# A change to a kernel

A Trainium2 kernel in Tile. Each change is traced through the code before it is run; then its result is given, and at the end why.

## The inputs

From the reference program:

~~~python
D_MODEL = 1024
BATCH = 1
SEQ = 1024
DEPTH = 1
D_MIX = D_MODEL
D_POOL = D_MIX // 2
POOL_WINDOWS = (2, 4, 8, 16)
N_POOL_GROUPS = len(POOL_WINDOWS)
POOL_GROUP = D_POOL // N_POOL_GROUPS
HEAD_DIM = 64
D_ATTN = D_MIX - D_POOL
N_HEADS = D_ATTN // HEAD_DIM
N_KV_HEADS = 2
GQA_GROUP = N_HEADS // N_KV_HEADS
D_KV = N_KV_HEADS * HEAD_DIM
WINDOW = 128
BLOCK = 128
IN_WIDTHS = (D_POOL, D_POOL, D_ATTN, D_KV, D_KV, D_ATTN)
D_IN = sum(IN_WIDTHS)
EPS = 1e-6
NEG_INF = -1e30
CHUNK = 64
Q_BLOCK = 128
H_FOX = 8
H_CHK = 8
W_FOX = H_FOX * HEAD_DIM
W_CHK = H_CHK * HEAD_DIM
LEFT_CHUNKS = 8
MAX_REL = 128
N_REL = 2 * MAX_REL + 1
N_BRANCH = 2
D_FF = 4 * D_MODEL
NEG = -1e30
N_IN = 3 * W_FOX + H_FOX + 3 * W_CHK + N_BRANCH * D_MODEL
SPLITS = tuple(np.cumsum([W_FOX, W_FOX, W_FOX, H_FOX, W_CHK, W_CHK, W_CHK]).tolist())
_drawn_inputs = setup_inputs
def setup_inputs(seed=0):
    out = dict(first_inputs(seed))
    for name, value in second_inputs(seed + 1).items():
        if name != "x":
            out[name + "_2"] = value
    return out
def setup_inputs(seed=0):
    import zlib
    import numpy as np
    out = dict(_drawn_inputs(seed))
    spreads = {}
    factors = {'attn_sinks': 5.432,
     'norm1_2': 8.0,
     'rel_bias_2': 3.264,
     'norm2_2': 3.597,
     'final_norm_2': 2.673}
    for name, (base, spread) in spreads.items():
        noise = np.random.default_rng([zlib.crc32(name.encode()), seed]).standard_normal(out[name].shape)
        drawn = base * np.exp(spread * noise) if base else spread * noise
        out[name] = __import__('jax').numpy.asarray(drawn.astype(out[name].dtype))
    for name, factor in factors.items():
        out[name] = (out[name] * factor).astype(out[name].dtype)
    return out
~~~

## The kernel

This version passes the check below. Parts that the changes do not touch are left out, as marked.

~~~python
import heapq
import math
from collections import deque
from contextlib import ExitStack
import concourse.bass as bass
import concourse.tile as tile
from concourse import mybir
from concourse.masks import make_identity
from concourse._compat import with_exitstack
F32 = mybir.dt.float32
F32R = mybir.dt.float32r
I32 = mybir.dt.int32
# ... lines 13 to 22 left out
class Emit:
# ... lines 24 to 28 left out
        self.sp = pool("row", 6)
        self.st = pool("stat", 12)
        self.mmp = pool("mm", 2, space=PSUM)
        self.ssp = pool("ss", 1, space=PSUM)
        self.tp = pool("tp", 2, space=PSUM)
# ... lines 34 to 40 left out
    def at(self, dt, fn, tag=None):
        self.seq += 1
        heapq.heappush(self.heap, (self.t + dt, self.seq, fn, tag))
        if tag is not None:
            self.pending[tag] = (self.t + dt, self.seq)
    def _pop(self):
        _, q, fn, tag = heapq.heappop(self.heap)
# ... lines 48 to 50 left out
    def need(self, tag):
        while tag in self.pending:
            self._pop()
    def flush(self):
        while self.heap:
            self._pop()
# ... lines 57 to 62 left out
    def u(self, dt=F32, name="u"):
        return self.up.tile([128, 512], dt, name=name, tag="u")
    def row(self, name="r"):
        return self.sp.tile([128, 1040], F32, name=name, tag="r")
    def stat(self, n=4, name="st"):
        return self.st.tile([128, 8], F32, name=name, tag="st")
    def mmt(self):
        self.turn += 1
        if self.wide:
            pool, tag = ((self.mmp, "mm"), (self.op, "O"), (self.tp, "T"))[self.turn % 3]
            return pool.tile([128, 512], F32, name="mm" + tag, tag=tag)
        if self.dense and self.turn % 2:
            return self.op.tile([128, 512], F32, name="mmo", tag="O")
        return self.mmp.tile([128, 512], F32, name="mm", tag="mm")
    def mm(self, out, lhsT, rhs, start, stop, skip=False):
        self.nc.tensor.matmul(out=out, lhsT=lhsT, rhs=rhs, start=start, stop=stop, skip_group_check=skip)
        n = rhs.shape[-1]
        self.pe(max(106.0, n / 2.4 + 3))
# ... lines 81 to 85 left out
    def lo(self, out, in0, hi, eng=None):
        (eng or self.nc.vector).tensor_tensor(out=out, in0=in0, in1=hi.bitcast(F32), op=ALU.subtract)
    def rstd(self, ss, n=1):
        p = self.nc.gpsimd
        y = self.stat(name="ry")[:, 0:n]
        p.tensor_scalar(out=y, in0=ss, scalar1=1.0 / D, scalar2=EPS, op0=ALU.mult, op1=ALU.add)
        p.tensor_tensor(out=y, in0=y, in1=self.mhalf[:, 0:n], op=ALU.pow)
        return y
class Weights:
    def __init__(self, e):
        self.e, self.specs, self.raw, self.parts = e, [], {}, {}
# ... lines 97 to 99 left out
        self.goal, self.next, self.gap = -1, 0.0, 2300.0
# ... lines 101 to 107 left out
        tiles = []
        for src, k in self.specs[i][1]:
# ... lines 110 to 112 left out
        self.raw[i] = tiles
# ... lines 114 to 133 left out
    def get(self, name, ahead=None, half=0):
# ... lines 135 to 138 left out
    def pop(self, name):
        return self.parts.pop(name)
class Stream:
    def __init__(self, e, gap):
        self.e, self.steps, self.pos, self.goal, self.next, self.gap = e, [], 0, 0, 0.0, gap
        self.mark = {}
        e.streams.append(self)
    def add(self, fn, key=None):
# ... lines 147 to 157 left out
    def need(self, key, ahead):
        i = self.mark[key]
        while self.pos < i:
            self._one()
        self.goal = max(self.goal, i + ahead)
class Filler:
# ... lines 164 to 168 left out
    def step(self):
        while True:
            if self.cur is None:
                if not self.items:
                    return None
                key, _, fn, *ready = self.items[0]
                if ready and not ready[0]():
                    return None
                self.items.popleft()
                self.cur = (key, fn())
            try:
                d = next(self.cur[1])
                self.left -= d
                return d
            except StopIteration:
                self.done.add(self.cur[0])
                self.cur = None
# ... lines 186 to 200 left out
    for _ in gen:
        pass
class Group:
    def __init__(self, e, kind, h, G, needs=()):
        self.e, self.kind, self.h, self.G, self.needs = e, kind, h, G, needs
        self.qs = list(range(4 * G, 4 * G + 4))
# ... lines 207 to 212 left out
        if kind == "swa":
            banks = [(0, 2), (1, 3)] if G == 0 else [(4, 6), (3, 5, 7)]
        elif G == 0:
            banks = [(0,), (1, 3), (2,)]
        elif kind == "fox":
            banks = [(0,), (1,), (2,), (3,), (4,), (5, 7), (6,)]
        else:
            banks = [(3,), (4,), (2, 0), (5, 7), (1, 6)]
        self.banks = []
        for bank in banks:
# ... lines 223 to 228 left out
        self.tiles = [self.qs[0:2], self.qs[2:4]] if pair else [[i] for i in self.qs]
# ... lines 230 to 234 left out
def block_kernel(ctx: ExitStack, tc: tile.TileContext, a: dict):
    e = Emit(ctx, tc, a)
    nc = e.nc
    W = Weights(e)
    ctx.enter_context(tc.manual_schedule())
    V, ACT, POOL, SY = nc.vector, nc.scalar, nc.gpsimd, nc.sync
    x_d, out_d = a["x"][0], a["out"][0]
# ... lines 242 to 256 left out
    for ch in range(2):
# ... lines 258 to 282 left out
    for ch in range(2):
# ... lines 284 to 288 left out
        eng.dma_start(out=r[:, 0:D], in_=x_d[t * 128:(t + 1) * 128, :])
        return r
    gains = cp.tile([128, 3, 8], F32, name="gains")
    def load_gain(i, n):
        SY.dma_start(out=gains[:, i], in_=a[n][0].rearrange("(k p) -> p k", p=128))
# ... lines 294 to 315 left out
        SY.dma_start(out=sinks, in_=a["attn_sinks"].to_broadcast([128, 8]))
        SY.dma_start(out=dist, in_=a["c_dist"])
        SY.dma_start(out=ratio, in_=a["c_ratio"])
        SY.dma_start(out=pscale, in_=a["pool_scale"][0].rearrange("(k p) -> p k", p=128))
        SY.dma_start(out=fb[:, 0:8], in_=a["forget_bias_2"].to_broadcast([128, 8]))
# ... lines 321 to 324 left out
        POOL.affine_select(out=tri, in_=ones, pattern=[[1, 128]], compare_op=ALU.is_ge, fill=0.0, base=0, channel_multiplier=-1)
        V.tensor_scalar(out=pscale, in0=pscale, scalar1=0.5, scalar2=None, op0=ALU.mult)
        V.tensor_scalar(out=nsinks, in0=sinks, scalar1=-1.0, scalar2=None, op0=ALU.mult)
# ... lines 328 to 334 left out
            ps = e.tp.tile([128, 512], F32, name="tp", tag="T")
# ... lines 336 to 341 left out
            def f(ps=ps, h=h, l=l, g=g):
                V.scalar_tensor_tensor(out=l, in0=ps, scalar=g, in1=h.bitcast(F32), op0=ALU.mult, op1=ALU.subtract)
# ... lines 344 to 346 left out
        for half in range(2):
            for k in range(KT):
                del hT[key, half, k]
    def g_T(name, half, key, evac, pop=False, ahead=None):
        parts = W.get(name, ahead, half)
        ps = e.mmt()
        for k in range(KT):
            wh, wl = parts[k // 4]
# ... lines 355 to 366 left out
        yield from g_T(name, 1, key, evac, pop=True)
# ... lines 368 to 375 left out
    def split(src, key=None, dt=0.0, store=None, eng=None):
        h, l = e.u(F32R, "sh"), e.u(F32R, "sl")
        e.at(dt, lambda: e.hi(h, src))
        e.at(dt + 600, lambda: e.lo(l, src, h, eng), key)
        return h, l
# ... lines 381 to 391 left out
                def f(q=q, r=r, hi_r=hi_r, lo_r=lo_r, sc=scales[j]):
                    V.scalar_tensor_tensor(out=q[lo_r], in0=ps[r], scalar=sc, in1=q[hi_r].bitcast(F32),
                                           op0=ALU.mult, op1=ALU.subtract)
# ... lines 395 to 419 left out
            def f(kh=kh, kl=kl, r=r, j=j):
                ACT.copy(kh[64:128], ps[r])
                V.tensor_tensor(out=kl[0:64], in0=ps[r], in1=kh[0:64].bitcast(F32), op=ALU.subtract)
# ... lines 423 to 428 left out
    def v_finish1(half):
        ps = e.tp.tile([128, 512], F32, name="tp", tag="T")
# ... lines 431 to 433 left out
        for j in range(2):
            v = e.u(F32R, "v")
            vv = v.rearrange("p (a d) -> p a d", d=128)
            src = ps[:, j * 256:(j + 1) * 256].rearrange("p (a d) -> p a d", d=64)
            ACT.copy(vv[:, :, 0:64], src)
            def f(vv=vv, src=src):
                V.tensor_tensor(out=vv[:, :, 64:128], in0=src, in1=vv[:, :, 0:64].bitcast(F32), op=ALU.subtract)
# ... lines 441 to 445 left out
    def g_V(kind, g, t, last):
        name = f"v{kind[0] if kind == 'chk' else 'a'}{g}"
        parts = W.get(name)
        half, c = t // 4, slice((t % 4) * 128, (t % 4) * 128 + 128)
        ps = e.mmt()
        for k in range(KT):
            wh, wl = parts[k // 2]
# ... lines 453 to 463 left out
        src = ps[:, 0:256].rearrange("p (a d) -> p a d", d=64)
        ACT.copy(vv[:, :, 0:64], src)
        def f():
            V.tensor_tensor(out=vv[:, :, 64:128], in0=src, in1=vv[:, :, 0:64].bitcast(F32), op=ALU.subtract)
# ... lines 468 to 483 left out
        POOL.affine_select(out=d[:, w - 128:w], in_=d[:, w - 128:w], pattern=[[-1, 128]], compare_op=ALU.is_ge,
                           fill=NEG, base=0, channel_multiplier=1)
# ... lines 486 to 488 left out
    def att_A(g, n):
        ps = e.ssp.tile([128, 1024], F32, name="S", tag="S")
        todo = [att_S(g, i, ps, 512 * (i % 2) if g.pair else 0) for i in g.tiles[n]]
        t = 100
        for w, f1, f2, f3, i in todo:
# ... lines 494 to 496 left out
            t3 = t + w * 0.83 + 400
# ... lines 498 to 500 left out
    def att_S(g, i, ps, off):
# ... lines 502 to 514 left out
        for half in range(2):
            lo, hi = max(k0, 512 * half), min(k1, 512 * half + 512)
# ... lines 517 to 523 left out
        src = ps[:, k0 + off:k1 + off]
# ... lines 525 to 543 left out
        def f1():
            V.tensor_tensor_reduce(out=d[:, 0:w], in0=src, in1=b, op0=ALU.add, op1=ALU.min,
                                   scale=sc, scalar=3e38, accum_out=nm)
            if kind == "swa":
                V.tensor_tensor(out=nm, in0=nm, in1=nsinks[:, h:h + 1], op=ALU.min)
# ... lines 549 to 568 left out
        for kb, qs, o in entries:
# ... lines 570 to 580 left out
        ps = e.tp.tile([128, 512], F32, name="tp", tag="T")
        entries, w = g.banks[n]
        for kb, qs, o in entries:
# ... lines 584 to 597 left out
    def o_done(g):
# ... lines 599 to 602 left out
        dst = OT[kind, p, G]
        tmp = e.u(name="otmp")
        O = g.O
        def f1():
            ACT.copy(tmp[0:64], O[64:128])
# ... lines 608 to 665 left out
    def transpose_quarter(half, qd, xs, gi, key):
        c = slice(256 * qd, 256 * qd + 256)
        bank = {}
        def some(kk, js):
            if kk not in bank:
                bank[kk] = (e.tp if kk % 2 else e.op).tile([128, 512], F32, name="tq", tag="T" if kk % 2 else "O")
# ... lines 672 to 676 left out
        for kk in range(4):
            some(kk, (0,))
        yield 872.0
        for kk in range(4):
            some(kk, (1,))
            ps = bank[kk]
            for k2 in range(2):
# ... lines 684 to 688 left out
                src = ps[:, 256 * k2:256 * k2 + 256]
                ACT.activation(h[:, c], src, AF.Copy, scale=g)
                def f(h=h, l=l, g=g, src=src):
                    V.scalar_tensor_tensor(out=l[:, c], in0=src, scalar=g, in1=h[:, c].bitcast(F32),
                                           op0=ALU.mult, op1=ALU.subtract)
                e.at(300, f, (key, half, k) if qd else (key, half, k, 0))
            yield 436.0
    def g_Tq(name, half, qd, key, ps):
        parts = W.get(name)
        c2 = slice(256 * qd, 256 * qd + 256)
        for k in range(KT):
            wh, wl = parts[k // 4]
# ... lines 701 to 707 left out
    def interleave(main, side, start, every):
        side, n = side(), 0
        for _ in main:
            t = start()
            if side is not None and t is not None and e.t >= t:
                n += 1
                if n % every == 0:
                    try:
                        next(side)
                    except StopIteration:
                        side = None
        if side is not None:
            run(side)
# ... lines 721 to 738 left out
    for _ in range(2):
        next(kq)
    prep_scale(r2, 0, 2, V)
    for _ in range(3):
# ... lines 743 to 751 left out
    for _ in range(4):
# ... lines 753 to 760 left out
    for _ in range(2):
# ... lines 762 to 775 left out
        SY.dma_start(out=r.rearrange("p (g f) -> p g f", g=4), in_=a["pool_w"][0].rearrange("g p f -> p g f"))
# ... lines 777 to 791 left out
    def pool_sums(g):
        src = ut.pop(g)
# ... lines 794 to 800 left out
        V.tensor_tensor(out=cur[:, 16:32], in0=cur[:, 16:32], in1=ratio[:, 16 * g:16 * g + 16], op=ALU.mult)
        V.scalar_tensor_tensor(out=cur[:, 16:1040], in0=cur[:, 16:1040], scalar=1.0 / w, in1=src[:, 16:1040],
                               op0=ALU.mult, op1=ALU.subtract)
        for half in range(2):
# ... lines 805 to 808 left out
        for half in halves:
# ... lines 810 to 812 left out
            ps = e.tp.tile([128, 512], F32, name="tp", tag="T")
# ... lines 814 to 820 left out
            def f(ps=ps, sg=sg, y=y):
                V.scalar_tensor_tensor(out=y, in0=ps, scalar=pscale[:, g:g + 1], in1=sg, op0=ALU.mult, op1=ALU.mult)
# ... lines 823 to 852 left out
    def n_group(ps, lhs, half, t, wparts, kts, ch=None):
        c = slice((t % 4) * 128, (t % 4) * 128 + 128)
        n = len(kts)
        for i, k in enumerate(kts):
            h, l = lhs[k, half]
            wh, wl = wparts[k]
# ... lines 859 to 864 left out
        SY.dma_start(out=gpost[j], in_=a["norm_post"][:, 512 * j:512 * j + 512].to_broadcast([128, 512]))
    y0, ssy = {}, {}
    wo_order = [4, 5, 6, 0, 1, 2, 7, 3]
    def out1(ch, ts):
        if ch not in wo:
            wo.clear()
            wp = wo[ch] = {}
            for j in range(4):
                parts = W.get(f"wo{ch}{j}", 3 - j)
# ... lines 874 to 896 left out
    def out1_evac(ch, t, ps):
# ... lines 898 to 901 left out
        ss = ssy[t]
# ... lines 903 to 909 left out
        def f1():
            POOL.tensor_tensor(out=ss[:, 2:3], in0=ss[:, 0:1], in1=ss[:, 1:2], op=ALU.add)
            r = e.rstd(ss[:, 2:3])
            for j in range(2):
                V.scalar_tensor_tensor(out=xt[j], in0=ys[j], scalar=r, in1=xt[j], op0=ALU.mult, op1=ALU.add)
# ... lines 915 to 953 left out
        SY.dma_start(out=r[:, 0:64].rearrange("p (k f) -> p k f", k=8),
                     in_=w_in2[:, 1536:1544].rearrange("(k p) f -> p k f", p=128))
# ... lines 956 to 969 left out
        ps = e.mmt()
# ... lines 971 to 981 left out
    def decay():
        fps = e.tp.tile([128, 512], F32, name="tp", tag="T")
# ... lines 984 to 989 left out
        part = lambda i: w[:, 64 * i:64 * i + 64]
# ... lines 991 to 993 left out
        def f1():
            V.tensor_tensor(out=three(f), in0=fv[:, :, 0:8], in1=three(t), op=ALU.add)
            V.tensor_tensor(out=f, in0=f, in1=fb, op=ALU.add)
            ACT.activation(t, f, AF.Abs)
            ACT.activation(t, t, AF.Exp, scale=-1.0)
# ... lines 999 to 1008 left out
        def f4():
            cps = e.tp.tile([128, 512], F32, name="tp", tag="T")
            nc.tensor.matmul(out=cps[:, 0:64], lhsT=tri, rhs=f, start=True, stop=False)
            nc.tensor.matmul(out=cps[:, 0:64], lhsT=ones, rhs=x, start=False, stop=True)
            cT[0] = cp.tile([128, 64], F32, name="cT")
            V.tensor_copy(cT[0], cps[:, 0:64])
            ft["p"] = cps
# ... lines 1016 to 1027 left out
    def cb_load(h):
        cb[h] = [e.u(name="cb") for _ in range(2)]
        cv = a["c_d"].rearrange("(t h) p -> h t p", h=8)
        for j in range(2):
            SY.dma_start(out=cb[h][j].rearrange("p (t c) -> p t c", c=128),
# ... lines 1033 to 1039 left out
    interleave(chain(g_f(0), *(g_V("fox", 0, t, False) for t in range(4)), g_T("ka0", 0, "h1", k_evac2("fox", 0)),
# ... lines 1041 to 1045 left out
    for _ in range(6):
# ... lines 1047 to 1049 left out
    def bias_setup():
        r = e.row("rb")
        SY.dma_start(out=r[0:8, 127:383], in_=a["rel_rev"][:, 0:256])
        V.tensor_copy(r[0:8, 0:127], r[0:8, 127:128].to_broadcast([8, 127]))
        SY.dma_start(out=a["e_d"], in_=r[0:8, 0:383])
        for h in range(8):
            SY.dma_start(out=a["k_d"][h].rearrange("(q c) -> q c", c=383), in_=a["e_d"][h:h + 1, :].to_broadcast([128, 383]))
    def bias_load(h):
        b = e.row("bias")
        SY.dma_start(out=b[:, 384:640],
                     in_=a["k_d"][h, 127:127 + 382 * 128].rearrange("(q c) -> q c", c=382)[:, 0:256])
        bias_of[h] = b
        e.at(4000, lambda: (
            V.tensor_copy(b[:, 0:384], b[:, 384:385].to_broadcast([128, 384])),
            POOL.memset(b[64:128, 0:64], NEG),
            POOL.memset(b[0:64, 576:640], NEG),
        ), ("bias", h))
    def g_evac(n):
        def evac(ps, half):
            g = e.u(name="g")
            ACT.activation(g, ps, AF.Tanh, scale=0.5)
            e.at(700, lambda: SY.dma_start(out=a["g_d"][n, half], in_=g), ("g", n, half))
        return evac
    ob = {}
    def pair_done2(kind, p, G, o):
        if kind == "fox":
            SY.dma_start(out=a["o_d"][p, G], in_=o)
        else:
            ob[p, G] = split(o, ("o", 4 + p, G), 600.0)
# ... lines 1079 to 1089 left out
    for name, c, kd in fill2:
        kind = "fox" if name[1:2] == "a" else "chk"
        if kd == "g":
            items.append((name, 10400.0, lambda name=name: unit(name, "h1", g_evac(int(name[1:])))))
        elif kd == "v":
            items.append((name, 20900.0, lambda name=name, kind=kind: unit_V(kind, int(name[2:]))))
        else:
            p = int(name[2:])
            items.append((name, 10400.0, lambda name=name, kind=kind, p=p, kd=kd: unit(name, "h1", ev[kd](kind, p))))
    groups = []
    for kind, l in (("fox", "a"), ("chk", "c")):
        for p in range(4):
            for j in range(2):
                for G in range(2):
# ... lines 1104 to 1106 left out
                    groups.append(Group(e, kind, 2 * p + j, G, nd))
    fl = Filler(items)
    e.need("decay")
    bias_setup()
    base_A = att_A
    def att_A_chk(g, j):
        if g.kind == "chk" and j == 0:
# ... lines 1114 to 1117 left out
            e.need(("bias", g.h))
# ... lines 1119 to 1125 left out
    def oa_load(p, G):
        orow[p, G] = e.u(name="oa")
        SY.dma_start(out=orow[p, G], in_=a["o_d"][p, G])
    def o_split():
        for half in range(2):
            for p in range(4):
                e.at(4000 + 2000 * (4 * half + p), lambda half=half, p=p: oT.__setitem__(
                    (p, half), split(orow.pop((p, half)), ("o", p, half))), ("os", p, half))
# ... lines 1134 to 1136 left out
    while fl.step() is not None:
        pass
    e.flush()
    drop_h("h1")
    for half in range(2):
# ... lines 1142 to 1145 left out
    def g_load(j):
        for half in range(2):
            for b in range(2):
                gt[b, j, half] = e.u(name="gl")
                SY.dma_start(out=gt[b, j, half], in_=a["g_d"][8 * b + j, half])
    def merge():
        g_load(0)
        for j in range(8):
            if j < 7:
                g_load(j + 1)
            parts = W.get(f"ab{j}", 1 if j < 5 else 4)
            for half in range(2):
                ps2 = []
                for b in range(2):
                    ps = e.mmt()
                    wh, wl = parts[b]
                    for k in range(4):
                        c = slice(k * 128, k * 128 + 128)
                        e.need(("o", 4 * b + k, half))
                        h, l = oT[4 * b + k, half]
                        e.mm(ps, wh[:, c], h, k == 0, False)
                        e.mm(ps, wh[:, c], l, False, False)
                        e.mm(ps, wl[:, c], h, False, k == 3)
                        yield 650.0
                    g = gt.pop((b, j, half))
                    e.at(50, lambda ps=ps, g=g: V.scalar_tensor_tensor(out=g, in0=g, scalar=1.0, in1=ps,
                                                                       op0=ALU.add, op1=ALU.mult))
                    ps2.append(g)
                ga, gb = ps2
                e.at(800, lambda ga=ga, gb=gb: V.tensor_tensor(out=ga, in0=ga, in1=gb, op=ALU.add))
                mT[j, half] = split(ga, ("m", j, half), 1600.0)
            W.pop(f"ab{j}")
    run(merge())
# ... lines 1179 to 1185 stand in the diff
    def out2(ch):
        wp = {}
        for t in range(2):
            x2_load(ch, t)
        for j in range(4):
            parts = W.get(f"wp{ch}{j}", 3 - j)
            wp[2 * j], wp[2 * j + 1] = parts
            W.pop(f"wp{ch}{j}")
        base = W.index[f"wp{ch}3"]
        for t in range(8):
# ... lines 1196 to 1204 stand in the diff
            yield from n_group(ps, mT, t // 4, t, wp, range(8))
            out2_evac(ch, t, ps)
            if t == 3 and ch == 1:
                for k in range(8):
                    del mT[k, 0]
    def out2_evac(ch, t, ps):
        xt = x2[t, ch]
        if ch == 0:
            ss2[t] = e.stat(name="ss2")
        ss = ss2[t]
        e.at(50, lambda: V.scalar_tensor_tensor(out=xt, in0=ps, scalar=0.5, in1=xt, op0=ALU.mult, op1=ALU.add))
        e.at(800, lambda: sumsq(xt, ss[:, ch:ch + 1]))
        if ch == 1:
            def f3():
                POOL.tensor_tensor(out=ss[:, 2:3], in0=ss[:, 0:1], in1=ss[:, 1:2], op=ALU.add)
                r = e.rstd(ss[:, 2:3])
                xs = e.row("xs")
# ... lines 1222 to 1229 stand in the diff
        def __init__(self):
# ... lines 1231 to 1237 stand in the diff
            self.loads.append(fn)
        def step(self, fn, *keys, mark=None):
            n = max([self.req[-1] if self.req else 0] + [self.of.get(k, 0) for k in keys])
            self.req.append(n)
# ... lines 1242 to 1248 stand in the diff
                self.loads[self.loaded]()
# ... lines 1250 to 1264 stand in the diff
                    self.raw[dst] = e.u(name="cb")
                eng.tensor_tensor(out=self.raw[dst], in0=self.raw[x], in1=self.raw[y], op=op)
            self.step(f, x, y)
    F = Feed()
    ADD, SUB = ALU.add, ALU.subtract
    N0 = 3
    for q in range(16):
        def ld(q=q):
            for n, c in (("b1", 2 * q), ("b2", 2 * q + 1)):
                for s in range(2):
                    r = e.u(name="wr")
                    SY.dma_start(out=r.rearrange("p (k f) -> p k f", k=4),
                                 in_=w_up[s * 512:(s + 1) * 512, c * 128:(c + 1) * 128].rearrange("(k p) f -> p k f", p=128))
                    F.raw[q, n, s] = r
# ... lines 1279 to 1350 stand in the diff
        HA[key, k] = (h, l)
        e.at(dt, lambda: e.hi(h, r))
        e.at(dt + 650, lambda: e.lo(l, r, h, eng), ("A", key, k))
    def tr4(half, k):
        ps = e.tp.tile([128, 512], F32, name="tp", tag="T")
        for j in range(4):
            e.tr(ps[:, j * 128:(j + 1) * 128], xs2[4 * half + j][:, k * 128:(k + 1) * 128], ident)
        return ps
    def prep0():
        for t in range(4):
            e.need(("xs2", t))
        for k in range(KT):
# ... lines 1363 to 1423 stand in the diff
        qs = range(N0)
        st = {}
        def keep(n, q, ps):
            st[n, q] = e.u(name="pk")
            ACT.copy(st[n, q], ps)
        for q in qs:
            ps = e.mmt()
            yield from prod(ps, q, 1, True, 6)
            e.at(50, lambda q=q, ps=ps: keep(1, q, ps), ("keep", q))
            e.need(("keep", q))
            yield from prod(ps, q, 2, False, 6)
            e.at(50, lambda q=q, ps=ps: c11(q, ps))
        for i in (4, 5):
            for q in qs:
                ps = e.mmt()
                yield from prod(ps, q, i, True, 8)
                e.at(50, lambda q=q, ps=ps, i=i: keep(i, q, ps))
        for q in qs:
            ps = e.mmt()
            yield from prod(ps, q, 6)
            e.at(50, lambda q=q, ps=ps: vadd(st[1, q], ps, st[1, q]))
        for q in qs:
            ps = e.mmt()
            yield from prod(ps, q, 7)
# ... lines 1448 to 1457 stand in the diff
            ps = e.mmt()
            yield from prod(ps, q, 3)
# ... lines 1460 to 1466 stand in the diff
        X = e.mmt()
        yield from prod(X, q, 1)
        def k1():
            st["u2"] = e.u(name="pk")
            ACT.copy(st["u2"], X)
        e.at(50, k1, ("k1", q))
        Y = e.mmt()
        yield from prod(Y, q, 6)
        e.need(("k1", q))
        e.at(50, lambda: vadd(st["u2"], Y, st["u2"]), ("u2", q))
        yield from prod(X, q, 2, False)
        e.at(50, lambda: c11(q, X))
        Z = e.mmt()
        yield from prod(Z, q, 7)
        def k3():
            st["u3"] = e.u(name="u3")
            vadd(st["u3"], Z, st["u2"])
        e.at(50, k3)
        Vb = e.mmt()
        yield from prod(Vb, q, 5)
# ... lines 1487 to 1609 stand in the diff
        "forget_bias_2", "w_branch_a_2", "w_branch_b_2", "w_out_2", "norm2_2", "w_up_2",
        "w_down_2", "final_norm_2"]
def kernel(**inputs):
    import numpy as np
    import concourse.bacc as _bacc
    import concourse.tile as _tile
    from concourse import mybir as _mybir
    from concourse.bass_utils import run_bass_kernel_spmd as _run
# ... lines 1618 to 1626 left out
    a = {n: nc.dram_tensor(f"in_{n}", v.shape, _mybir.dt.from_np(v.dtype), kind="ExternalInput").ap()
         for n, v in arrays.items()}
    a["out"] = nc.dram_tensor("out_0", (1, S, D), F32, kind="ExternalOutput").ap()
    for n, shape in (("x1_d", (S, D)), ("g_d", (16, 2, 128, 512)), ("o_d", (4, 2, 128, 512)), ("c_d", (64, 128)),
                     ("e_d", (8, 383)), ("k_d", (8, 128 * 383))):
        a[n] = nc.dram_tensor(n, shape, F32).ap()
# ... lines 1633 to 1636 left out
~~~

## The check

Each version is built for the chip and then run in the instruction-level simulator with its race detector on. The run must end, and the outputs must be finite and agree with the reference within bounds. A version can fail by a data race, a semaphore race, a deadlock, NaN or inf, wrong values, a read of memory that it has not written, or a refusal by the build. The simulator fills memory that was never written with NaN and refuses most reads of bytes that still belong to an earlier tile. Tile gives a tile its slot at its first write; tiles of one tag take their slots in the order in which the code first writes them, while other ready work may be reordered; a deadlock over slots is found when the kernel is built.

## Change 1, to the kernel above

~~~diff
--- before.py
+++ after.py
@@ -1179,7 +1179,7 @@
     oT.clear()
     x2, ss2, xs2, xs2_t = {}, {}, {}, {}
     x2_d = nc.dram_tensor("x2_d", (S, D), F32).ap()
-    hid_d = nc.dram_tensor("hid_d", (32, 2, 128, 512), F32).ap()
+    hid_d = nc.dram_tensor("hid_d", (16, 8, 128, 512), F32).ap()
     def x2_load(ch, t):
         x2[t, ch] = e.u(name="x2")
         SY.dma_start(out=x2[t, ch], in_=a["x1_d"][t * 128:(t + 1) * 128, ch * 512:(ch + 1) * 512])
@@ -1196,9 +1196,9 @@
             if t + 2 < 8:
                 x2_load(ch, t + 2)
             W.want(0, base + min(5, (t + 1) // 2 + 1), base + min(4 if ch == 0 else 3, (t + 2) // 2))
-            if ch == 1 and t >= 4:
-                F.load(3 * (t - 4) // 2, 3 * (t - 3) // 2)
-                F.ahead(max(0, t - 4) * 2)
+            if ch == 1 and t >= 3:
+                F.load(0, t - 2)
+                F.ahead(6 * min(N0, t - 3))
             for k in range(8):
                 e.need(("m", k, t // 4))
             ps = e.mmt()
@@ -1222,8 +1222,10 @@
                 for j in range(2):
                     V.tensor_scalar(out=xs[:, 512 * j:512 * j + 512], in0=x2[t, j], scalar1=r, scalar2=None, op0=ALU.mult)
                 xs2[t] = xs
-                for j in range(2):
-                    SY.dma_start(out=x2_d[t * 128:(t + 1) * 128, 512 * j:512 * j + 512], in_=x2.pop((t, j)))
+                def f4():
+                    for j in range(2):
+                        SY.dma_start(out=x2_d[t * 128:(t + 1) * 128, 512 * j:512 * j + 512], in_=x2.pop((t, j)))
+                e.at(2500, f4)
             e.at(1700, f3, ("xs2", t))
             xs2_t[t] = e.t + 4500
     class Feed:
@@ -1231,7 +1233,7 @@
             self.s = Stream(e, 1500.0)
             self.raw, self.parts = {}, {}
             self.loads, self.loaded, self.n_lo = [], 0, 0
-            self.req, self.look, self.of = [], 11, {}
+            self.req, self.look, self.of, self.late = [], 11, {}, []
         def source(self, fn, *keys):
             for k in keys:
                 self.of[k] = len(self.loads) + 1
@@ -1242,7 +1244,10 @@
             i = len(self.req) - 1
             def f():
                 self.load(0, self.req[min(i + self.look, len(self.req) - 1)])
+                n = len(self.late)
                 fn()
+                for _ in range(n):
+                    self.late.pop(0)()
             self.s.add(f, mark)
         def load(self, lo, hi):
             while self.loaded < min(hi, len(self.loads)):
@@ -1250,15 +1255,23 @@
                 self.loaded += 1
         def ahead(self, n):
             self.s.goal = max(self.s.goal, n)
-        def split(self, src, dst, last, cyc):
+        def split(self, src, dst, last, on_dve=0):
             def f():
                 r = self.raw.pop(src) if last else self.raw[src]
                 h, l = e.u(F32R, "fh"), e.u(F32R, "fl")
                 e.hi(h, r)
                 self.n_lo += 1
-                e.lo(l, r, h, V if self.n_lo % 7 in cyc else POOL)
+                eng = V if self.n_lo * on_dve % 14 < on_dve else POOL
+                self.late.append(lambda: e.lo(l, r, h, eng))
                 self.parts[dst] = (h, l)
             self.step(f, src, mark=dst)
+        def flush(self, n=0):
+            while len(self.late) > n:
+                self.late.pop(0)()
+        def take(self, key, ahead):
+            self.s.need(key, ahead)
+            self.flush()
+            return self.parts.pop(key)
         def comb(self, dst, x, y, op, eng=V):
             def f():
                 if dst not in self.raw:
@@ -1279,72 +1292,66 @@
         F.source(ld, *((q, n, i) for n in ("b1", "b2") for i in range(2)))
     B11, B21, B12, B22 = ("b1", 0), ("b1", 1), ("b2", 0), ("b2", 1)
     def up_steps(qs):
-        sp = lambda q, b, i, last: F.split((q, *b), (q, i), last, ())
+        sp = lambda q, b, i, last: F.split((q, *b), (q, i), last)
         cm = lambda q, d, x, y: F.comb((q, *d), (q, *x), (q, *y), SUB)
         T3 = ("t3", 0)
         if len(qs) > 1:
             for q in qs:
                 sp(q, B11, 1, False), sp(q, B21, 2, False)
-            for q in qs:
-                cm(q, T3, B22, B12), cm(q, B12, B12, B11), cm(q, B11, B22, B12), cm(q, B21, B21, B11), sp(q, B21, 4, True)
-            for b, i in ((B12, 5), (B11, 6), (T3, 7), (B22, 3)):
+                cm(q, T3, B12, B22), cm(q, B12, B12, B11), cm(q, B11, B22, B12), cm(q, B21, B21, B11)
+            for b, i in ((B21, 4), (B12, 5), (B11, 6), (T3, 7), (B22, 3)):
                 for q in qs:
                     sp(q, b, i, True)
         else:
             q = qs[0]
             sp(q, B11, 1, False)
-            cm(q, T3, B22, B12), cm(q, B12, B12, B11), cm(q, B11, B22, B12), sp(q, B11, 6, False)
-            sp(q, B21, 2, False), sp(q, T3, 7, True), sp(q, B12, 5, True)
+            cm(q, T3, B12, B22), cm(q, B12, B12, B11), cm(q, B11, B22, B12)
+            sp(q, B21, 2, False), sp(q, B11, 6, False)
             cm(q, B21, B21, B11)
             F.step(lambda: F.raw.pop((q, *B11)))
-            sp(q, B21, 4, True), sp(q, B22, 3, True)
+            sp(q, T3, 7, True), sp(q, B12, 5, True), sp(q, B21, 4, True), sp(q, B22, 3, True)
     up_steps(range(N0))
     for q in range(N0, 16):
         up_steps([q])
     n_up = len(F.s.steps)
-    def a_load(q, n, j, half):
+    ANAME = {1: "11", 2: "12", 3: "s4", 4: "22", 5: "s1", 6: "s2", 7: "s3"}
+    def a_load(q, i):
         r = e.u(name="ha")
-        SY.dma_start(out=r, in_=hid_d[2 * q + j, half])
-        F.raw[q, "a", n] = r
+        SY.dma_start(out=r, in_=hid_d[q, i])
+        F.raw[q, "a", i] = r
     def w_load(q, n, j, ch):
         r = e.u(name="wr")
         SY.dma_start(out=r, in_=w_down[(2 * q + j) * 128:(2 * q + j + 1) * 128, ch * 512:(ch + 1) * 512])
         F.raw[q, "w", n] = r
+    ORDER = (1, 2, 7, 6, 4, 5, 3)
+    def down_steps(c):
+        qs = range(4 * c, 4 * c + 4)
+        src = lambda q, i, *w: F.source(lambda: (a_load(q, i), *(w_load(q, *x) for x in w)), (q, "a", i),
+                                        *((q, "w", x[0]) for x in w))
+        for q in qs:
+            src(q, 1, ("11", 0, 0))
+        for q in qs:
+            src(q, 2, ("21", 1, 0), ("22", 1, 1), ("12", 0, 1))
+        for i in ORDER[2:]:
+            for q in qs:
+                src(q, i)
+        def sp(q, m, n, i, last=True):
+            F.split((q, m, n), (q, m, i), last, 5)
+        def cm(q, d, x, y):
+            F.comb((q, "w", d), (q, "w", x), (q, "w", y), SUB)
+        for q in qs:
+            sp(q, "a", 1, 1), sp(q, "w", "11", 1, False)
+        for q in qs:
+            cm(q, "t3", "12", "22"), sp(q, "a", 2, 2), sp(q, "w", "21", 2, False)
+        for q in qs:
+            cm(q, "12", "12", "11"), sp(q, "a", 7, 7), cm(q, "11", "22", "12"), sp(q, "w", "t3", 7)
+        for q in qs:
+            cm(q, "21", "21", "11"), sp(q, "a", 6, 6), sp(q, "w", "11", 6)
+        for i, n in ((4, "21"), (5, "12"), (3, "22")):
+            for q in qs:
+                sp(q, "a", i, i), sp(q, "w", n, i)
     for c in range(4):
-        qs = range(4 * c, 4 * c + 4)
-        for q in qs:
-            F.source(lambda q=q: (a_load(q, "11", 0, 0), w_load(q, "11", 0, 0)), (q, "a", "11"), (q, "w", "11"))
-        for q in qs:
-            F.source(lambda q=q: (a_load(q, "12", 1, 0), w_load(q, "21", 1, 0)), (q, "a", "12"), (q, "w", "21"))
-        for q in qs:
-            F.source(lambda q=q: (a_load(q, "21", 0, 1), w_load(q, "22", 1, 1)), (q, "a", "21"), (q, "w", "22"))
-            F.source(lambda q=q: (w_load(q, "12", 0, 1), a_load(q, "22", 1, 1)), (q, "w", "12"), (q, "a", "22"))
-        def sp(q, m, n, i, last):
-            F.split((q, m, n), (q, m, i), last, (3, 6))
-        def cm(q, m, d, x, y, op=SUB):
-            F.comb((q, m, d), (q, m, x), (q, m, y), op)
-        for q in qs:
-            sp(q, "a", "11", 1, False), sp(q, "w", "11", 1, False)
-        for q in qs:
-            sp(q, "a", "12", 2, False), sp(q, "w", "21", 2, False)
-        for q in qs:
-            cm(q, "a", "s3", "11", "21"), sp(q, "a", "s3", 7, True), cm(q, "w", "t3", "22", "12"), sp(q, "w", "t3", 7, True)
-        for q in qs:
-            cm(q, "a", "21", "21", "22", ADD), sp(q, "a", "21", 5, False), cm(q, "w", "12", "12", "11"), sp(q, "w", "12", 5, False)
-        for q in qs:
-            cm(q, "a", "11", "21", "11"), sp(q, "a", "11", 6, False), cm(q, "w", "11", "22", "12"), sp(q, "w", "11", 6, False)
-        for q in qs:
-            def drop(q=q):
-                F.raw.pop((q, "a", "21")), F.raw.pop((q, "w", "12"))
-            F.step(drop)
-            sp(q, "a", "22", 4, True), cm(q, "w", "21", "21", "11"), sp(q, "w", "21", 4, True)
-        for q in qs:
-            def drop2(q=q):
-                F.raw.pop((q, "w", "11"))
-            F.step(drop2)
-            cm(q, "a", "12", "12", "11")
-            F.step(lambda q=q: F.raw.pop((q, "a", "11")))
-            sp(q, "a", "12", 3, True), sp(q, "w", "22", 3, True)
+        down_steps(c)
     HA, HR = {}, {}
     def asplit(key, k, r, dt, eng):
         h, l = e.u(F32R, "hh"), e.u(F32R, "hl")
@@ -1363,61 +1370,77 @@
             ps = tr4(0, k)
             key = ("11", k) if k < 4 else ("12", k - 4)
             r = HR[key] = e.u(name="hr")
-            e.at(50, lambda ps=ps, r=r, k=k: V.tensor_scalar(out=r, in0=ps, scalar1=gains[:, 2, k:k + 1], scalar2=None, op0=ALU.mult))
-            asplit(*key, r, 750, POOL if k % 2 else V)
+            h, l = HA[key] = e.u(F32R, "hh"), e.u(F32R, "hl")
+            g = gains[:, 2, k:k + 1]
+            e.at(50, lambda ps=ps, h=h, g=g: ACT.activation(h, ps, AF.Copy, scale=g))
+            e.at(650, lambda ps=ps, r=r, g=g: ACT.activation(r, ps, AF.Copy, scale=g))
+            e.at(800, lambda ps=ps, h=h, l=l, g=g: V.scalar_tensor_tensor(
+                out=l, in0=ps, scalar=g, in1=h.bitcast(F32), op0=ALU.mult, op1=SUB), ("A", *key))
             yield 436.0
         for t in range(4):
             xs2.pop(t)
     def prep1():
         for t in range(4, 8):
             e.need(("xs2", t))
-        r21, r22 = {}, {}
         for k in range(4):
-            for n, kk in ((r21, k), (r22, k + 4)):
-                ps = tr4(1, kk)
-                r = n[k] = e.u(name="hr")
-                g = gains[:, 2, kk:kk + 1]
-                if n is r21:
-                    e.at(50, lambda ps=ps, r=r, g=g: V.tensor_scalar(out=r, in0=ps, scalar1=g, scalar2=None, op0=ALU.mult))
-                else:
-                    e.at(50, lambda ps=ps, r=r, g=g: ACT.activation(r, ps, AF.Copy, scale=g))
-            asplit("22", k, r22[k], 750, POOL)
+            if k:
+                e.need(("s2", k - 1))
+            p21, p22 = tr4(1, k), tr4(1, k + 4)
+            g1, g2 = gains[:, 2, k:k + 1], gains[:, 2, k + 4:k + 5]
+            r11, r12 = HR.pop(("11", k)), HR.pop(("12", k))
+            x21, s1, s3, s2 = (e.u(name="hr") for _ in range(4))
+            h, l = HA["22", k] = e.u(F32R, "hh"), e.u(F32R, "hl")
+            stt = lambda out, ps, g, y, op: V.scalar_tensor_tensor(out=out, in0=ps, scalar=g, in1=y, op0=ALU.mult, op1=op)
+            e.at(50, lambda p22=p22, h=h, g2=g2: ACT.activation(h, p22, AF.Copy, scale=g2))
+            e.at(50, lambda p21=p21, x21=x21, g1=g1: V.tensor_scalar(out=x21, in0=p21, scalar1=g1, scalar2=None, op0=ALU.mult))
+            e.at(800, lambda p21=p21, s3=s3, g1=g1, r11=r11: stt(s3, p21, g1, r11, SUB))
+            e.at(1500, lambda p22=p22, s1=s1, g2=g2, x21=x21: stt(s1, p22, g2, x21, ADD))
+            e.at(2200, lambda p22=p22, l=l, g2=g2, h=h: stt(l, p22, g2, h.bitcast(F32), SUB), ("A", "22", k))
+            e.at(2900, lambda p22=p22, s2=s2, g2=g2, s3=s3: stt(s2, p22, g2, s3, ADD), ("s2", k))
+            asplit("s1", k, s1, 2400, POOL)
+            asplit("s3", k, s3, 4500, POOL)
+            asplit("s2", k, s2, 5500, V)
+            e.at(12000 + 1000 * k, lambda r12=r12, s2=s2: V.tensor_tensor(out=r12, in0=r12, in1=s2, op=SUB))
+            asplit("s4", k, r12, 14000 + 1000 * k, POOL)
             yield 872.0
         for t in range(4, 8):
             xs2.pop(t)
-        def comb(out, x, y, op, dt, eng):
-            e.at(dt, lambda: eng.tensor_tensor(out=out, in0=x, in1=y, op=op))
+    def prod(ps, q, i, first=True, ahead=11):
+        wh, wl = F.take((q, i), ahead)
         for k in range(4):
-            r11, r12, x21, x22 = HR.pop(("11", k)), HR.pop(("12", k)), r21[k], r22[k]
-            s1 = e.u(name="hr")
-            comb(s1, x21, x22, ADD, 300 + 700 * k, V)
-            asplit("s1", k, s1, 1000 + 1300 * k, V)
-            comb(x21, r11, x21, SUB, 2000 + 1400 * k, POOL)
-            dt = 5000 + 2000 * k
-            comb(r11, s1, r11, SUB, dt, V)
-            asplit("s2", k, r11, dt + 700, V)
-            comb(r12, r12, r11, SUB, dt + 8000, V)
-            asplit("s3", k, x21, dt + 8700, POOL)
-            asplit("s4", k, r12, dt + 17000, POOL)
-    AKEY = {1: "11", 2: "12", 3: "s4", 4: "22", 5: "s1", 6: "s2", 7: "s3"}
-    def prod(ps, q, i, first=True, ahead=11):
-        F.s.need((q, i), ahead)
-        wh, wl = F.parts.pop((q, i))
-        for k in range(4):
-            e.need(("A", AKEY[i], k))
-            h, l = HA[AKEY[i], k]
+            e.need(("A", ANAME[i], k))
+            h, l = HA[ANAME[i], k]
             c = slice(k * 128, k * 128 + 128)
             e.mm(ps, wh[:, c], h, first and k == 0, False, not first)
             e.mm(ps, wh[:, c], l, False, False, not first)
             e.mm(ps, wl[:, c], h, False, k == 3, not first)
             yield 650.0
-    def hid_out(c, q, j, half):
-        V.scalar_tensor_tensor(out=c, in0=c, scalar=0.0, in1=c, op0=ALU.max, op1=ALU.mult)
-        SY.dma_start(out=hid_d[2 * q + j, half], in_=c)
+    hs = {}
+    def store(q, i, c):
+        e.at(1500, lambda: SY.dma_start(out=hid_d[q, i], in_=c))
+    def relu2(c, src, q, n, dt=650):
+        def f():
+            ACT.activation(c, src, AF.Relu)
+            ACT.activation(c, c, AF.Square)
+            hs[q, n] = c
+            if len([1 for x in hs if x[0] == q]) == 4:
+                e.at(1500, lambda: sums(q))
+        e.at(dt, f)
+    def sums(q):
+        h11, h12, h21, h22 = (hs.pop((q, n)) for n in ("11", "12", "21", "22"))
+        s1, s3 = e.u(name="hc"), e.u(name="hc")
+        V.tensor_tensor(out=s3, in0=h21, in1=h11, op=SUB)
+        V.tensor_tensor(out=s1, in0=h21, in1=h22, op=ADD)
+        store(q, 1, h11), store(q, 4, h22), store(q, 5, s1), store(q, 7, s3)
+        s2 = h21
+        def f():
+            V.tensor_tensor(out=s2, in0=h22, in1=s3, op=ADD)
+            s4 = e.u(name="hc")
+            V.tensor_tensor(out=s4, in0=h12, in1=s2, op=SUB)
+            store(q, 2, h12), store(q, 6, s2), store(q, 3, s4)
+        e.at(1800, f)
     def c11(q, ps):
-        r = e.u(name="hc")
-        ACT.activation(r, ps, AF.Relu)
-        e.at(650, lambda: hid_out(r, q, 0, 0))
+        relu2(e.u(name="hc"), ps, q, "11", 0)
     def vadd(out, ps, sb):
         V.tensor_tensor(out=out, in0=ps, in1=sb, op=ADD)
     def up_first():
@@ -1448,10 +1471,11 @@
             def f(q=q, ps=ps):
                 u3 = e.u(name="u3")
                 vadd(u3, ps, st[1, q])
-                V.tensor_tensor(out=st[4, q], in0=st[4, q], in1=u3, op=ADD)
-                hid_out(st.pop((4, q)), q, 0, 1)
+                c = st.pop((4, q))
+                V.tensor_tensor(out=c, in0=c, in1=u3, op=ADD)
+                relu2(c, c, q, "21")
                 V.tensor_tensor(out=u3, in0=st[5, q], in1=u3, op=ADD)
-                hid_out(u3, q, 1, 1)
+                relu2(u3, u3, q, "22")
                 V.tensor_tensor(out=st[1, q], in0=st[1, q], in1=st.pop((5, q)), op=ADD)
             e.at(50, f)
         for q in qs:
@@ -1460,7 +1484,7 @@
             def f(q=q, ps=ps):
                 c = st.pop((1, q))
                 vadd(c, ps, c)
-                hid_out(c, q, 1, 0)
+                relu2(c, c, q, "12")
             e.at(50, f)
     def up_pair(q):
         st = {}
@@ -1487,123 +1511,122 @@
         def k5():
             c = e.u(name="hc")
             vadd(c, Vb, st["u3"])
-            e.at(700, lambda: hid_out(c, q, 1, 1))
+            relu2(c, c, q, "22")
         e.at(50, k5, ("k5", q))
         Wb = e.mmt()
         yield from prod(Wb, q, 4)
         def k4():
             c = st.pop("u3")
             vadd(c, Wb, c)
-            e.at(700, lambda: hid_out(c, q, 0, 1))
+            relu2(c, c, q, "21")
         e.at(50, k4)
         e.need(("k5", q))
         yield from prod(Vb, q, 3, False)
         def k2():
             c = st.pop("u2")
             vadd(c, Vb, c)
-            hid_out(c, q, 1, 0)
+            relu2(c, c, q, "12")
         e.at(50, k2)
     run(out2(0))
     interleave(out2(1), prep0, lambda: xs2_t.get(3), 2)
     mT.clear()
+    interleave(up_first(), prep1, lambda: xs2_t[7], 4)
     e.wide = True
-    interleave(up_first(), prep1, lambda: xs2_t[7], 1)
     for q in range(N0, 16):
         run(up_pair(q))
-    e.flush()
     HA.clear()
-    acc, xr2 = {}, {}
-    ORDER = (1, 2, 7, 5, 6, 4, 3)
+    acc, U2 = {}, {}
     gfin = e.row("gf")
     SY.dma_start(out=gfin[:, 0:D], in_=a["final_norm_2"].unsqueeze(0).to_broadcast([128, D]))
-    def x_load(t, ch):
-        xr2[t, ch] = e.u(name="x2")
-        SY.dma_start(out=xr2[t, ch], in_=x2_d[t * 128:(t + 1) * 128, 512 * ch:512 * ch + 512])
+    def x_load(i, t):
+        row, ch = {2: (t, 0), 4: (t + 4, 0), 5: (t + 4, 1), 3: (t, 1)}[i]
+        g = acc[i, t] = e.u(name="x2")
+        SY.dma_start(out=g, in_=x2_d[row * 128:(row + 1) * 128, 512 * ch:512 * ch + 512])
+    banks = {}
     def down_prod(c, i):
         qs = range(4 * c, 4 * c + 4)
-        F.s.gap, F.look = 850.0, 24
+        F.s.gap, F.look = 800.0, 14
         for q in qs:
-            F.s.need((q, "w", i), 16)
+            F.s.need((q, "w", i), 14)
+        F.flush()
         ops = [(F.parts.pop((q, "a", i)), F.parts.pop((q, "w", i))) for q in qs]
+        go_on = i in (2, 3)
         for t in range(4):
             tc_ = slice(t * 128, t * 128 + 128)
-            ps = e.mmt()
+            if go_on:
+                e.need(("bank", t))
+            else:
+                banks[t] = e.mmt()
+            ps = banks[t]
             for j, ((h, l), (wh, wl)) in enumerate(ops):
-                e.mm(ps, h[:, tc_], wh, j == 0, False)
-                e.mm(ps, h[:, tc_], wl, False, False)
-                e.mm(ps, l[:, tc_], wh, False, j == 3)
+                e.mm(ps, h[:, tc_], wh, j == 0 and not go_on, False, go_on)
+                e.mm(ps, h[:, tc_], wl, False, False, go_on)
+                e.mm(ps, l[:, tc_], wh, False, j == 3, go_on)
                 yield 650.0
-            if c == 0:
+            if go_on:
+                del banks[t]
+            if c == 0 and i in (1, 7):
                 g = acc[i, t] = e.u(name="acc")
-                e.at(50, lambda ps=ps, g=g: ACT.copy(g, ps))
-            elif c < 3 or i not in (3, 4):
-                g = acc[i, t]
-                e.at(50, lambda ps=ps, g=g: vadd(g, ps, g))
-                if c == 3:
-                    e.at(700, lambda i=i, t=t: partial(i, t), ("part", i, t))
-            else:
-                last_rows(i, t, ps)
-    def partial(i, t):
-        v = lambda o, x, y: V.tensor_tensor(out=o, in0=x, in1=y, op=ADD)
-        if i == 2:
-            x = xr2[t, 0]
-            v(x, x, acc.pop((2, t)))
-            v(x, x, acc[1, t])
-        elif i == 7:
-            x = xr2[t + 4, 0]
-            v(x, x, acc.pop((4, t)))
-            g = acc[7, t]
-            v(x, x, g)
-        elif i == 5:
-            x = xr2[t, 1]
-            v(x, x, acc.pop((3, t)))
-            v(x, x, acc[5, t])
-            x = xr2[t + 4, 1]
-            v(x, x, acc.pop((5, t)))
-            v(x, x, acc.pop((7, t)))
-        elif i == 6:
-            u = acc.pop((6, t))
-            v(u, u, acc.pop((1, t)))
-            for x in (xr2[t, 1], xr2[t + 4, 0], xr2[t + 4, 1]):
-                v(x, x, u)
+                e.at(50, lambda ps=ps, g=g: ACT.copy(g, ps), ("bank", t))
+                continue
+            g = acc[1 if i == 6 else i, t]
+            e.at(50, lambda ps=ps, g=g: vadd(g, ps, g), ("bank", t))
+            if c == 3:
+                finish(i, t)
     ssf, xgf = {}, {}
-    def gain_sq(t, ch, n):
+    def square(t, ch, x, n):
         if t not in ssf:
             ssf[t] = e.stat(name="ss3")
-            xgf[t] = {}
-        y = xgf[t][ch] = e.u(name="xg")
-        x = xr2.pop((t, ch))
-        V.tensor_tensor(out=y, in0=x, in1=gfin[:, 512 * ch:512 * ch + 512], op=ALU.mult)
+        xgf[t, ch] = x
         sumsq(x, ssf[t][:, n:n + 1])
-    def last_rows(i, t, ps):
-        row, ch = (t + 4, 0) if i == 4 else (t, 1)
-        def f():
-            if i == 4:
-                e.need(("part", 6, t))
-                gain_sq(row, 1, 0)
+    def finish(i, t):
+        if i == 2:
+            e.at(800, lambda: square(t, 0, acc.pop((2, t)), 0))
+        elif i == 6:
+            def f():
+                u, d = acc.pop((1, t)), acc.pop((7, t))
+                V.tensor_tensor(out=acc[3, t], in0=acc[3, t], in1=u, op=ADD)
+                V.tensor_tensor(out=d, in0=d, in1=u, op=ADD)
+                for n in (4, 5):
+                    V.tensor_tensor(out=acc[n, t], in0=acc[n, t], in1=d, op=ADD)
+            e.at(100, f, ("comb", t))
+        elif i == 4:
+            e.at(800, lambda: square(t + 4, 0, acc.pop((4, t)), 0))
+        elif i == 5:
+            e.at(800, lambda: square(t + 4, 1, acc.pop((5, t)), 1))
+            e.at(2000, lambda: last(t + 4))
+        elif i == 3:
+            tail = t == 3
+            if tail:
+                e.at(-2500, lambda: gain(t, 0))
+            def f():
+                square(t, 1, acc.pop((3, t)), 1)
+                if tail:
+                    gain(t, 1)
+            e.at(800, f)
+            e.at(1700, lambda: last(t, tail))
+    def gain(t, ch):
+        y = e.u(name="xg")
+        V.tensor_tensor(out=y, in0=xgf[t, ch], in1=gfin[:, 512 * ch:512 * ch + 512], op=ALU.mult)
+        xgf[t, ch] = y
+    def last(row, tail=False):
+        ss, x = ssf.pop(row), [xgf.pop((row, ch)) for ch in range(2)]
+        POOL.tensor_tensor(out=ss[:, 2:3], in0=ss[:, 0:1], in1=ss[:, 1:2], op=ADD)
+        r = e.rstd(ss[:, 2:3])
+        for ch in range(2):
+            if not tail:
+                V.scalar_tensor_tensor(out=x[ch], in0=x[ch], scalar=r, in1=gfin[:, 512 * ch:512 * ch + 512],
+                                       op0=ALU.mult, op1=ALU.mult)
+            elif ch == 0:
+                V.tensor_scalar(out=x[ch], in0=x[ch], scalar1=r, scalar2=None, op0=ALU.mult)
             else:
-                gain_sq(row, 0, 0)
-        e.at(-3000, f, ("other", row))
-        def f1():
-            x = xr2[row, ch]
-            vadd(x, ps, x)
-            gain_sq(row, ch, 1)
-        def fin():
-            ss, xg = ssf.pop(row), xgf.pop(row)
-            POOL.tensor_tensor(out=ss[:, 2:3], in0=ss[:, 0:1], in1=ss[:, 1:2], op=ADD)
-            r = e.rstd(ss[:, 2:3])
-            V.tensor_scalar(out=xg[0], in0=xg[0], scalar1=r, scalar2=None, op0=ALU.mult)
-            ACT.activation(xg[1], xg[1], AF.Copy, scale=r)
-            for j in range(2):
-                SY.dma_start(out=out_d[row * 128:(row + 1) * 128, 512 * j:512 * j + 512], in_=xg[j])
-        e.at(50, f1)
-        e.at(1700, fin)
+                ACT.activation(x[ch], x[ch], AF.Copy, scale=r)
+            SY.dma_start(out=out_d[row * 128:(row + 1) * 128, 512 * ch:512 * ch + 512], in_=x[ch])
     for c in range(4):
-        for n, i in enumerate(ORDER):
-            if c == 3 and n < 2:
-                for t in range(4 * n, 4 * n + 4):
-                    for ch in range(2):
-                        x_load(t, ch)
+        for i in ORDER:
+            if c == 0 and i in (2, 4, 5, 3):
+                for t in range(4):
+                    x_load(i, t)
             run(down_prod(c, i))
     e.flush()
 _INS = ["x", "w_in", "pool_w", "pool_scale", "attn_sinks", "w_out", "norm_pre", "norm_post", "norm1_2", "w_in_2",
~~~

### Trace

1. Hunks in order.
- `hid_d` becomes `(16, 8, 128, 512)`, indexed `[q, i]`.
- `out2` changes its `F.load`/`F.ahead` counts; the `x2_d` stores move into `f4` at +2500.
- `Feed` gains `late`, `flush`, `take`; `split` defers its `lo`.
- `up_steps` is reordered and the sign of `T3` flips. `down_steps` loads ready-made sums, so the A-side combs go.
- `prep0`/`prep1` build s1..s4 from two PSUM tiles of tag "T". `prod` uses `take`.
- `hid_out` becomes `relu2`/`sums`/`store`. `e.wide = True` moves after `up_first`; one `e.flush()` goes.
- `down_prod` continues products 2 and 3 in the banks of 1 and 5. The tail becomes `finish`, `square`, `gain`, `last`.

2. Does the deferred `lo` read a raw tile that a comb has already overwritten? The wrapper takes `n = len(self.late)`, runs `fn()`, then pops n entries, so a `lo` is emitted after exactly one further step.
- First loop, q=0: split B11, split B21 (B11's lo follows), comb T3 (B21's lo follows), then B12, B11, B21 in place. Both lo's precede the overwrites.
- Single q: split B11, comb T3 (lo follows), B12, B11, split B21, split B11→6 (B21's lo follows), comb B21 (B11's lo follows, and that comb only reads B11).
- Down: w11's lo comes after the next q's split or after comb t3; w21's comes after a t3 or a "12" comb. `cm(q, "21", ...)` is a phase later.
No in-place write gets ahead of its lo.

3. Is `parts` consumed before its lo exists? `take` calls `self.flush()` before the pop, and `down_prod` calls `F.flush()` before `F.parts.pop`. The closure holds `r` after `raw.pop`. Closed.

4. Weight algebra. T3 = B12−B22 is taken before B12 changes. Then B12 := B12−B11, B11 := B22−B12, B21 := B21−B11. The A side has s3 = x21−r11, where it was r11−r21; both signs flip, so product 7 is unchanged. s2 = x22+s3 = x21+x22−r11 equals the old s1−r11. s4 = r12−s2. Consistent.

5. `prep1`: each k takes two "T" tiles and tp has 2 buffers. Readers sit at 50, 800, 1500, 2200 and 2900, and `e.need(("s2", k - 1))` emits the last of them before the next `tr4`. `up_first` no longer draws "T", because `wide` is set only after it. Each `stt` has one PSUM input and one SBUF input; the Trainium skill's PSUM page allows VectorE at most one tensor input from PSUM. Times respect the dependences: s1 written 1500, split 2400; s3 800, 4500; s2 2900, 5500; r12 12000+1000k, split 14000+1000k.

6. With `every` = 4, is `HA["22", k]` set before product 4 of `up_first`? `e.need` on an absent tag returns at once, so a late side would give a KeyError. Each yield costs 3·216.3 ≈ 649 ns, and the side may run from +4500, so counting starts at yield 7. Side steps fall at yields 10, 14, 18 and 22, giving k=0..3. Product 4 begins after 3·8 = 24 yields. `asplit` fills `HA` for s1..s4 in those same side steps. It closes with a small margin.

7. Hidden outputs. Old `(j, half)` (0,0), (0,1), (1,0), (1,1) become "11", "21", "12", "22"; each call in `up_first`, `k5`, `k4`, `k2` maps accordingly. `sums` runs 1500 after the fourth entry: s3 = h21−h11 and s1 = h21+h22 come before h21 is overwritten by s2 = h22+s3; s4 = h12−s2. Stores 1,4,5,7,2,6,3 match the seven indices of `a_load(q, i)`.

8. Can a load of `hid_d` be emitted before its store, now that `e.flush()` is gone? Up look-ahead is 11 goal steps plus `look` 11, so it reaches about 22 steps into `down_steps(0)`. These cover q = 0..3, whose stores came at least eleven `up_pair` calls earlier. q = 15's last store trails by about 50+650+1500+1800+1500 ns, while its loads come near the end of chunk 2, over 100 µs on. Closed.

9. Down order. Steps follow 1,2,7,6,4,5,3, as `ORDER` does, with "a" before "w" each time, so needing the "w" mark covers both. `sp(q, "w", "11", 6)` pops 11 after comb 21 used it.

10. Banks. Product 1 at t=0 gets `banks[0]` with start at j=0, and is read at +50 under tag ("bank", 0). Product 2 first calls `e.need(("bank", t))`, so the read precedes the next matmul in the trace; then start is false and `skip` is true. The PSUM page has such a matmul add where the bit is set, and no other tile occupies the bank in between. It also permits a synchronised mid-group read. Products 7, 6, 4 take fresh banks: five consecutive turns over three tags place at most two tiles per tag. mm and tp have 2 buffers; O's count is left out.

11. Output algebra. acc[2] = x+P1+P2. acc[1] = P1+P6. acc[3] = x+P5+P3, since 3 continues bank 5. acc[5] = x+P5; acc[4] = x+P4. At c=3, i=6, `f` at 100 follows the vadd at 50: acc[3] += U2, and acc[4], acc[5] += U2+P7. Rows (t,0), (t,1), (t+4,0), (t+4,1) get C11, C12, C21, C22, as `x_load` places them. The remaining c=3 parts of 4, 5, 3 are added afterwards, before `square`.

12. Tail, t=3: `gain(3, 0)` reads `xgf[3, 0]`, set in product 2. `gain(3, 1)` follows `square`. `last` then scales by r only; other rows multiply by r and `gfin`. Each result has one gain and one r.

13. Stats: rows 0..3 get one after product 2, rows 4..7 after product 4, so eight `ss3` are live plus one `ry`; the pool has 12. The eight `ss2` tiles stay in a dictionary but have no later access, and releases depend on a tile's accessors. Nine fits. Could the "u" pool run out? h11 now lives until `sums`, but the accumulators fall from 28 plus 16 x tiles to 24, and `look` falls from 24 to 14. The pool's count is left out, so the total cannot be formed.

14. Weighing: every value, order and name followed above holds. The riskiest new access is product 2 adding onto a bank just read for product 1; `e.need(("bank", t))` closes it. Residual doubt lies in "u" slots, where deferred lo's hold raw tiles one step longer, and would appear as a build deadlock. The forecast is a pass.

Verdict before the run: it passes the check (chance of passing: 80 in 100).

### Result

The version passed the check.

## Why change 1 passed

A near version deadlocked:

~~~text
DeadlockException: Deadlock detected!
Tile tp_12369 (needed by I-12370, InstMatmult from kernel.py::82) is waiting for a slot of tag 'T' of pool 'tp' (bufs=2); all of that tag's slots are held by mmT_12344, tp_12364.
If the tiles on a line above must be live at the same time, raise bufs= for their tag or give some of them another tag.
  line 1654, in kernel: with _tile.TileContext(nc) as tc:
~~~

From that version to this one:

~~~diff
--- before.py
+++ after.py
@@ -1281,5 +1281,5 @@
     F = Feed()
     ADD, SUB = ALU.add, ALU.subtract
-    N0 = 4
+    N0 = 3
     for q in range(16):
         def ld(q=q):
@@ -1384,4 +1384,6 @@
             e.need(("xs2", t))
         for k in range(4):
+            if k:
+                e.need(("s2", k - 1))
             p21, p22 = tr4(1, k), tr4(1, k + 4)
             g1, g2 = gains[:, 2, k:k + 1], gains[:, 2, k + 4:k + 5]
@@ -1395,5 +1397,5 @@
             e.at(1500, lambda p22=p22, s1=s1, g2=g2, x21=x21: stt(s1, p22, g2, x21, ADD))
             e.at(2200, lambda p22=p22, l=l, g2=g2, h=h: stt(l, p22, g2, h.bitcast(F32), SUB), ("A", "22", k))
-            e.at(2900, lambda p22=p22, s2=s2, g2=g2, s3=s3: stt(s2, p22, g2, s3, ADD))
+            e.at(2900, lambda p22=p22, s2=s2, g2=g2, s3=s3: stt(s2, p22, g2, s3, ADD), ("s2", k))
             asplit("s1", k, s1, 2400, POOL)
             asplit("s3", k, s3, 4500, POOL)
@@ -1529,6 +1531,6 @@
     interleave(out2(1), prep0, lambda: xs2_t.get(3), 2)
     mT.clear()
+    interleave(up_first(), prep1, lambda: xs2_t[7], 4)
     e.wide = True
-    interleave(up_first(), prep1, lambda: xs2_t[7], 6)
     for q in range(N0, 16):
         run(up_pair(q))
@@ -1544,7 +1546,7 @@
     def down_prod(c, i):
         qs = range(4 * c, 4 * c + 4)
-        F.s.gap, F.look = 800.0, 24
+        F.s.gap, F.look = 800.0, 14
         for q in qs:
-            F.s.need((q, "w", i), 24)
+            F.s.need((q, "w", i), 14)
         F.flush()
         ops = [(F.parts.pop((q, "a", i)), F.parts.pop((q, "w", i))) for q in qs]
~~~

The easiest place to break is tag "T": `prep1` draws both `p21` and `p22` from the two-slot pool `tp` in one side step, with an `up_first` product open.

What keeps it right is the order of two lines: `interleave(up_first(), prep1, lambda: xs2_t[7], 4)` runs before `e.wide = True`. While `wide` is false, `mmt` takes only "mm" or "O" banks, so both "T" slots serve the transposes.

In the near version `e.wide = True` came first, and the message names a tile called `mmT` as a holder. `tp_12364`, four transposes and `tp_12369` fit the numbering, so these are likely one step's `p21` and `p22`. The product's remaining matmuls or its evacuation likely come later in the code than the transposes that wait for its slot. The deciding rule is in the code and the message: two slots, three tiles live at once.

`e.need(("s2", k - 1))` guards the next step's reuse. Four main yields are about 2596 ns, short of the last "T" reader at +2900; the near version's six gave about 3894 ns. Without that wait the four-yield version is not run.

On a chip. No chip run of this version is shown, and a pass in the simulator leaves that open.

The trace in hindsight. The forecast was right. Step 5 decided it: `up_first` "no longer draws "T", because `wide` is set only after it", and the `s2` wait emits the last reader before the next `tr4`. Recounts hold: side steps at yields 10, 14, 18 and 22 against product 4 after 24; accumulators from 28 plus 16 to 24; nine stat tiles of 12. Step 14 ranked product 2's bank as the riskiest access, while the near version broke in the place step 5 closed. The pass settles the doubts over "u" slots and O's count, which rested on left-out lines. Step 6's timing also leans on the left-out body of `pe`.

To carry over. When a side generator that takes several PSUM tiles of one tag is interleaved with a product, check which tags the product's allocator may draw at that moment, and count the tiles live together against that tag's slots. When the interleave interval shrinks, compare it with the last reader's delay.
